# A change to a kernel

A Trainium2 kernel in raw Bass. Each change is traced through the code before it is run; then its result is given, and at the end why.

## The inputs

From the reference program:

~~~python
D_MODEL = 1024
BATCH = 1
SEQ = 1024
DEPTH = 2
DEC_BATCH = 8
DEC_SEQ = 8
PAST_LEN = 1024
PAGE_SIZE = 128
H_A = 4
DH_A = D_MODEL // 8
W_A = H_A * DH_A
CHUNK_A = 64
DH = 64
ROT_DIM = DH // 4
ROPE_THETA = 500000.0
BLK = 128
DIL_WINDOWS = (128, 512, 2048)
DIL_RATES = (1, 4, 16)
N_DIL = 3
H_B = D_MODEL // (2 * DH)
W_B = H_B * DH
H_C = D_MODEL // DH
KV_C = 2
WIN_C = 128
D_FF = 4 * D_MODEL
N_AB = (DEPTH + 1) // 2
N_C = DEPTH // 2
ALPHA = (2.0 * DEPTH) ** 0.25
BETA = (8.0 * DEPTH) ** -0.25
LN_EPS = 1e-5
IN_AB = 4 * W_A + 2 * H_A + 3 * N_DIL * W_B
OUT_AB = W_A + W_B
IN_C = (H_C + 2 * KV_C) * DH
OUT_C = H_C * DH
kernel_name = 'hybrid_mlstm_dilated_swa_decoder_step'
_drawn_inputs = setup_inputs
def setup_inputs(seed: int = 0) -> dict:
    key = jax.random.key(seed)
    ks = jax.random.split(key, 24)
    def nrm(k, shape, scale):
        return jax.random.normal(k, shape, jnp.float32) * scale
    b_gate = jnp.concatenate([nrm(ks[10], (N_AB, H_A), 0.1),
                              jnp.linspace(3.0, 6.0, H_A, dtype=jnp.float32)[None, :] + nrm(ks[11], (N_AB, H_A), 0.1)], axis=-1)
    return {
        'x_prompt': nrm(ks[0], (BATCH, SEQ, D_MODEL), 1.0),
        'x_sample': nrm(ks[1], (DEC_BATCH, DEC_SEQ, D_MODEL), 1.0),
        'state_mlstm_C': nrm(ks[2], (N_AB, DEC_BATCH, H_A, DH_A, DH_A), DH_A ** -0.5),
        'state_mlstm_n': nrm(ks[3], (N_AB, DEC_BATCH, H_A, DH_A), 0.5),
        'state_mlstm_m': nrm(ks[4], (N_AB, DEC_BATCH, H_A), 1.0),
        'cache_dil1_kv': nrm(ks[5], (N_AB, DEC_BATCH, min(DIL_WINDOWS[0], PAST_LEN), 2, H_B, DH), 1.0),
        'cache_dil2_kv': nrm(ks[6], (N_AB, DEC_BATCH, min(DIL_WINDOWS[1], PAST_LEN), 2, H_B, DH), 1.0),
        'cache_dil3_kv': nrm(ks[7], (N_AB, DEC_BATCH, min(DIL_WINDOWS[2], PAST_LEN), 2, H_B, DH), 1.0),
        'cache_swa_kv': nrm(ks[8], (N_C, DEC_BATCH, min(WIN_C, PAST_LEN), 2, KV_C, DH), 1.0),
        'w_in_ab': nrm(ks[9], (N_AB, D_MODEL, IN_AB), D_MODEL ** -0.5),
        'b_gate_ab': b_gate,
        'w_out_ab': nrm(ks[12], (N_AB, OUT_AB, D_MODEL), BETA * OUT_AB ** -0.5),
        'w_in_c': nrm(ks[13], (N_C, D_MODEL, IN_C), D_MODEL ** -0.5),
        'sinks_c': nrm(ks[14], (N_C, H_C), 0.5),
        'w_out_c': nrm(ks[15], (N_C, OUT_C, D_MODEL), BETA * OUT_C ** -0.5),
        'ln1_g': 1.0 + nrm(ks[16], (DEPTH, D_MODEL), 0.05),
        'ln1_b': nrm(ks[17], (DEPTH, D_MODEL), 0.02),
        'ln2_g': 1.0 + nrm(ks[18], (DEPTH, D_MODEL), 0.05),
        'ln2_b': nrm(ks[19], (DEPTH, D_MODEL), 0.02),
        'w_up': nrm(ks[20], (DEPTH, D_MODEL, D_FF), D_MODEL ** -0.5),
        'w_down': nrm(ks[21], (DEPTH, D_FF, D_MODEL), BETA * D_FF ** -0.5),
    }
def setup_inputs(seed=0):
    import zlib
    import numpy as np
    out = dict(_drawn_inputs(seed))
    spreads = {}
    factors = {'sinks_c': 8.0}
    for name, (base, spread) in spreads.items():
        noise = np.random.default_rng([zlib.crc32(name.encode()), seed]).standard_normal(out[name].shape)
        drawn = base * np.exp(spread * noise) if base else spread * noise
        out[name] = __import__('jax').numpy.asarray(drawn.astype(out[name].dtype))
    for name, factor in factors.items():
        out[name] = (out[name] * factor).astype(out[name].dtype)
    return out
~~~

## The kernel

This version passes the check below. Parts that the changes do not touch are left out, as marked.

~~~python
from contextlib import ExitStack
import numpy as np
import concourse.bass as bass
from concourse import mybir
F32 = mybir.dt.float32
F32R = mybir.dt.float32r
ALU = mybir.AluOpType
ACT = mybir.ActivationFunctionType
AX = mybir.AxisListType
P = 128
D = 1024
KT = D // P
SEQ = 1024
NT = SEQ // P
BD, TD = 8, 8
NS = BD * TD
# ... lines 17 to 19 left out
HB, DH = 8, 64
WB = HB * DH
NG = 3
# ... lines 23 to 30 left out
SCALE = DH ** -0.5
NEG = -1e30
# ... lines 33 to 60 left out
    sel = np.zeros((P, HA * P))
# ... lines 62 to 91 left out
    at, cols = {}, 0
# ... lines 93 to 98 left out
class Count:
    def __init__(self, sem, per=1, credit=0, pre=0):
        self.sem, self.per, self.credit, self.pre = sem, per, credit, pre
    def done(self, n, c=0, back=0):
        return n * self.per + (self.credit + self.pre + c + 1 - back)
def hold(eng):
    eng.nop(nofuse=True)
# ... lines 106 to 156 left out
    cst = env["cst"]
    ident = cst("ident")
    with ExitStack() as ctx:
        def sb(nm, shape):
            return ctx.enter_context(nc.sbuf_tensor(f"{name}_{nm}", shape, F32))
        def ps(nm):
            return ctx.enter_context(nc.psum_tensor(f"{name}_{nm}", [P, 512], F32))
        def sem(nm):
            return env["sems"].enter_context(nc.semaphore(f"{name}_{nm}"))
# ... lines 166 to 170 left out
        kT = [sb(f"kT{i}", [P, UT, P]) for i in range(2)]
        VW = ZW - QW - KW
        vb = [sb(f"vb{i}", [P, VW]) for i in range(2)]
        prob = sb("prob", [P, H, NK])
        pT = sb("pT", [P, PAIRS, 4 if prev else 2, P])
        osb = [sb(f"o{i}", [P, H * DH + 2 * H]) for i in range(2)]
        nmx = sb("nmx", [P, H])
# ... lines 178 to 183 left out
            rden = sb("rden", [P, H])
        mask_odd = cst(cfg["mask"])
        ps_z = [ps(f"ps_z{i}") for i in range(2)]
        ps_t = [ps(f"ps_t{i}") for i in range(2)]
        ps_s = [ps(f"ps_s{i}") for i in range(2)]
        ps_o = [ps(f"ps_o{i}") for i in range(H * DH // 512)]
# ... lines 190 to 194 left out
        t_full = Count(sem("t_full"), U, pre=2)
        t_free = Count(sem("t_free"), U, pre=2, credit=2)
        z_full = Count(sem("z_full"), NCH)
        z_free = Count(sem("z_free"), NCH, credit=2)
        s_full = Count(sem("s_full"), PAIRS)
        s_free = Count(sem("s_free"), PAIRS, credit=2)
        max_ready = Count(sem("max_ready"), H // 4)
# ... lines 202 to 206 left out
        o_full = Count(sem("o_full"), 1, credit=1)
        o_free = Count(sem("o_free"), 1, credit=1)
# ... lines 209 to 401 left out
            def link(ins):
                steps[0] += 1
                ins.then_inc(dve_step, 1)
                dve.wait_ge(dve_step, base[0] + steps[0])
# ... lines 406 to 487 left out
def mlstm(nc, env, cfg):
# ... lines 489 to 491 left out
    W, w_sems, cst = cfg["w"], cfg["w_sems"], env["cst"]
    ident, sel, ones = cst("ident"), cst("sel"), cst("ones")
    KSCALE = DA ** -0.5
    with ExitStack() as ctx:
        def sb(nm, shape):
            return ctx.enter_context(nc.sbuf_tensor(f"m_{nm}", shape, F32))
        def sem(nm):
            return env["sems"].enter_context(nc.semaphore(f"m_{nm}"))
# ... lines 500 to 507 left out
        kT = sb("kT", [P, HA, P])
# ... lines 509 to 514 left out
        cols = sb("cols", [P, P])
# ... lines 516 to 529 left out
        t_full, t_free = Count(sem("t_full"), U, pre=2), Count(sem("t_free"), U, pre=2, credit=2)
        z_full, z_free = Count(sem("z_full"), NCH), Count(sem("z_free"), NCH, credit=2)
        abs_ready, log_ready, z_ready = (Count(sem(s)) for s in ("abs_ready", "log_ready", "z_ready"))
        rows_ready, d_full, s_full = (Count(sem(s)) for s in ("rows_ready", "d_full", "s_full"))
# ... lines 534 to 543 left out
        ps_t = [ps(f"ps_t{i}") for i in range(2)]
        ps_s, ps_d, ps_o, ps_m = ps("ps_s"), ps("ps_d"), ps("ps_o"), ps("ps_m")
        def head(t, h, w=P):
            return t[:, h * w:(h + 1) * w]
        def tbank(par, c):
            return ps_t[(par * U + c) % 2] if c >= 0 else ps_t[c % 2]
        with nc.Block() as block:
# ... lines 551 to 583 left out
            def _(pe):
                def x_transposes(n, c, i_next, par):
                    pe.wait_ge(x_loaded[par], 16 * (i_next + 1))
                    for half in range(2):
                        bank = tbank(par ^ 1, c + half) if c >= 0 else ps_t[half]
# ... lines 589 to 647 left out
            def _(act):
# ... lines 649 to 651 left out
                def x_out(n, c, par):
                    for half in range(2):
                        bank = tbank(par ^ 1, c + half) if c >= 0 else ps_t[half]
# ... lines 655 to 706 left out
            def _(dve):
                steps, base = [0], [0]
                def link(ins):
                    steps[0] += 1
                    ins.then_inc(dve_step, 1)
                    dve.wait_ge(dve_step, base[0] + steps[0])
                def z_out(n, par, chunks):
                    for c in chunks:
                        dve.wait_ge(z_full.sem, z_full.done(n, c))
                        src = ps_z[(par * NCH + c) % 2][:, 0:widths[c]]
# ... lines 717 to 737 left out
                per_pair = 2 * 12
# ... lines 739 to 795 left out
        mlstm_sample(nc, env, cfg, dict(z=z[0], logs=logs[0], qT=qT, kT=kT, sb=sb, sem=sem, ctx=ctx))
def mlstm_sample(nc, env, cfg, m):
    z, logs, qT, kT, sb, sem, ctx = (m[k] for k in ("z", "logs", "qT", "kT", "sb", "sem", "ctx"))
    cst = env["cst"]
    ident, sel, ones, blk = cst("ident"), cst("sel"), cst("ones"), cst("blk")
# ... lines 801 to 808 left out
    cols = sb("s_cols", [NS, P])
# ... lines 810 to 820 left out
    loaded, cleared, stored = sem("s_loaded"), sem("s_cleared"), sem("s_stored")
    qk_full, qk_out, rows_out, scanned, d_full = (sem(f"s_{x}") for x in ("qk_full", "qk_out", "rows_out", "scanned", "d_full"))
    cols_out, ecol_out, il_out, masked, w_out, sw_out = (sem(f"s_{x}") for x in ("cols_out", "ecol_out", "il_out", "masked", "w_out", "sw_out"))
    kw_out, vb_out, qn_out, inter_full, inter_out, n_full = (sem(f"s_{x}") for x in ("kw_out", "vb_out", "qn_out", "inter_full", "inter_out", "n_full"))
    num_out, back_full, sig_out, c_full, c_out, ga_out, nn_out, step = (sem(f"s_{x}") for x in ("num_out", "back_full", "sig_out", "c_full", "c_out", "ga_out", "nn_out", "step"))
    A, B, S, Dm, X, Y, N, M = (ctx.enter_context(nc.psum_tensor(f"m_s_ps{i}", [P, 512], F32)) for i in range(8))
    with nc.Block() as block:
# ... lines 828 to 863 left out
        def _(pe):
# ... lines 865 to 895 left out
            last.then_inc(n_full, 1)
# ... lines 897 to 910 left out
        def _(act):
            act.wait_ge(qk_full, 1)
            nc.scalar.copy(lrow[:, :], B[0:HA, 0:NS])
            nc.scalar.copy(frow[:, :], B[32:32 + HA, 0:NS]).then_inc(rows_out, 1)
            nc.scalar.copy(qT[:, :, 0:NS], A[:, 0:HA * NS].rearrange("p (h t) -> p h t", t=NS))
            nc.scalar.copy(kT[:, :, 0:NS], A[:, HA * NS:2 * HA * NS].rearrange("p (h t) -> p h t", t=NS)).then_inc(qk_out, 1)
            nc.scalar.activation(sig[:, :], z[0:NS, 3 * WA:4 * WA], ACT.Exp, scale=-1.0).then_inc(sig_out, 1)
            act.wait_ge(d_full, 1)
            nc.scalar.copy(cols[:, :], X[0:NS, 0:P]).then_inc(cols_out, 1)
            nc.scalar.activation(il[:, :], M[:, 0:HA * BD], ACT.Exp).then_inc(il_out, 1)
# ... lines 921 to 923 left out
            nc.scalar.activation(ecol[:, 2 * HA:3 * HA], cols[:, 96:96 + HA], ACT.Exp).then_inc(ecol_out, 1)
# ... lines 925 to 929 left out
            nc.scalar.copy(inter[:, :, 0:NS], Y[:, 0:HA * NS].rearrange("p (h t) -> p h t", t=NS)).then_inc(inter_out, 1)
            act.wait_ge(n_full, 1)
            nc.scalar.copy(num_in[:, :], N[0:NS, :]).then_inc(num_out, 1)
        @block.vector
        def _(dve):
            count = [0]
            def link(ins):
                count[0] += 1
                ins.then_inc(step, 1)
                dve.wait_ge(step, count[0])
            def by_seq(t):
                return t.rearrange("p (b t) -> p b t", t=TD)
            dve.wait_ge(loaded, 16 * (HA + 5))
# ... lines 943 to 954 left out
            dve.tensor_tensor(by_seq(rows[32:32 + HA, 0:NS]), by_seq(urow[:, :]), end.broadcast_to([HA, BD, TD]), ALU.add)
            dve.tensor_tensor(by_seq(rows[96:96 + HA, 0:NS]), by_seq(rrow[:, :]),
                              m0[:, :].rearrange("h (b o) -> h b o", o=1).broadcast_to([HA, BD, TD]), ALU.add)
            link(dve.tensor_tensor(ial[:, :].rearrange("h (b o) -> h b o", o=1), end, m0[:, :].rearrange("h (b o) -> h b o", o=1), ALU.add))
            dve.tensor_tensor(ild[:, :, :], ident[0:HA, 0:HA].rearrange("h (g o) -> h g o", o=1).broadcast_to([HA, HA, BD]),
                              ial[:, :].rearrange("h (o b) -> h o b", o=1).broadcast_to([HA, HA, BD]), ALU.mult)\
                .then_inc(scanned, 1)
            dve.wait_ge(d_full, 1)
            dve.tensor_tensor(wt[:, :, :], Dm[0:NS, 0:HA * NS].rearrange("p (h t) -> p h t", t=NS),
                              cst("m_sampleT")[0:NS, :].rearrange("p (o t) -> p o t", o=1).broadcast_to([NS, HA, NS]),
# ... lines 965 to 969 left out
            for h in range(HA):
                last = dve.tensor_tensor(by_seq(qn[:, h, :]), by_seq(qT[:, h, 0:NS]),
                                         n0[:, h, :].rearrange("p (b o) -> p b o", o=1).broadcast_to([P, BD, TD]), ALU.mult)
# ... lines 973 to 975 left out
            link(dve.reciprocal(sig[:, :], sig[:, :]))
# ... lines 977 to 985 left out
            dve.reciprocal(nq[:, 2 * HA:3 * HA], nq[:, 0:HA])
            for h in range(HA):
                c = slice(h * P, (h + 1) * P)
                last = dve.scalar_tensor_tensor(out=num[:, c], in0=A[0:NS, c], scalar=ecol[:, 2 * HA + h:2 * HA + h + 1],
                                                in1=num_in[:, c], op0=ALU.mult, op1=ALU.add)
            link(last)
            for h in range(HA):
                c = slice(h * P, (h + 1) * P)
                last = dve.scalar_tensor_tensor(out=ga[:, c], in0=num[:, c], scalar=nq[:, 2 * HA + h:2 * HA + h + 1],
                                                in1=sig[:, c], op0=ALU.mult, op1=ALU.mult)
            last.then_inc(ga_out, 1)
            dve.wait_ge(il_out, 1)
            for u in range(2 * HA):
                h, half = u // 2, u % 2
                dve.wait_ge(c_full, u + 1)
                for q in range(4):
                    b = 4 * half + q
                    last = dve.scalar_tensor_tensor(out=C0[:, b // 2, b % 2, h, :], in0=C0[:, b // 2, b % 2, h, :],
                                                    scalar=il[:, h * BD + b:h * BD + b + 1],
                                                    in1=(B, X)[u % 2][:, q * DA:(q + 1) * DA], op0=ALU.mult, op1=ALU.add)
                last.then_inc(c_out, 1)
            n_all = n0[:, :, :].rearrange("p h b -> p (h b)")
            link(dve.tensor_tensor(n_all, n_all, il[:, :], ALU.mult))
            dve.tensor_tensor(n_all, n_all, M[:, 64:64 + HA * BD], ALU.add).then_inc(nn_out, 1)
@own_semaphores
def sample_attention(nc, env, cfg):
    cst = env["cst"]
    ident = cst("ident")
    NB = 9
    ROWS = HB * TD
    KEYS = NB * P + NG * TD
    with ExitStack() as ctx:
        def sb(nm, shape):
            return ctx.enter_context(nc.sbuf_tensor(f"s_{nm}", shape, F32))
        def ps(nm):
            return ctx.enter_context(nc.psum_tensor(f"s_{nm}", [P, 512], F32))
        def sem(nm):
            return env["sems"].enter_context(nc.semaphore(f"sa_{nm}"))
        kv = [sb(f"kv{i}", [P, NB, 2 * WB]) for i in range(2)]
        new = [sb(f"new{i}", [TD, 3, NG, WB]) for i in range(2)]
        qk_new = sb("qk_new", [P, 2, NG * 4, TD])
        qblk = sb("qblk", [P, NG, 4, ROWS])
        kT = [sb(f"kT{i}", [P, 4, P]) for i in range(2)]
        prob = sb("prob", [ROWS, KEYS])
        mx = sb("mx", [ROWS, 4])
        nmx = sb("nmx", [ROWS, 1])
        den = sb("den", [ROWS, 1])
# ... lines 1033 to 1054 stand in the diff
                def load(i, par):
# ... lines 1056 to 1074 stand in the diff
                with sp.Fori(0, BD // 2 - 1) as i:
                    for par in range(2):
# ... lines 1077 to 1173 stand in the diff
                def link(ins):
# ... lines 1175 to 1212 stand in the diff
    ident = cst("ident")
    KV, G = KVC * DH, HC // KVC
    KEYS = P + TD
    Q, HB4 = BD * P // 512, 512 // P
    with ExitStack() as ctx:
        def sb(nm, shape):
            return ctx.enter_context(nc.sbuf_tensor(f"w_{nm}", shape, F32))
        def ps(nm):
            return ctx.enter_context(nc.psum_tensor(f"w_{nm}", [P, 512], F32))
        def sem(nm):
            return env["sems"].enter_context(nc.semaphore(f"ws_{nm}"))
        kv = sb("kv", [P, BD, 2 * KV])
        new = sb("new", [NS, (HC + 2 * KVC) * DH])
        qT = sb("qT", [P, BD, HC, TD])
        kT = sb("kT", [P, BD, P])
        knT = sb("knT", [P, NS])
        prob = sb("prob", [P, BD, KEYS])
        pn = sb("pn", [P, BD * (NS + TD)])
        mx, nmx, den, sk = (sb(x, [P, BD]) for x in ("mx", "nmx", "den", "sk"))
        sinkc = sb("sinkc", [P, 1])
        pT = sb("pT", [P, BD, P])
        pnT = sb("pnT", [NS, BD, P])
        ob = sb("ob", [P, BD, DH])
        ps_q, ps_n, ps_sn = ps("ps_q"), ps("ps_n"), ps("ps_sn")
        ps_k = [ps(f"ps_k{i}") for i in range(Q)]
        ps_s = [ps(f"ps_s{i}") for i in range(Q)]
        kv_loaded, new_loaded, sink_loaded, cleared, step, stored = (
            sem(x) for x in ("kv_loaded", "new_loaded", "sink_loaded", "cleared", "step", "stored"))
        q_full, q_out, k_full, k_out, s_full, nmx_ready, e_done, pn_ready, pt_full, pt_out, o_full, ob_ready = (
            sem(x) for x in ("q_full", "q_out", "k_full", "k_out", "s_full", "nmx_ready", "e_done", "pn_ready", "pt_full",
                             "pt_out", "o_full", "ob_ready"))
        def blocks(bank, w=P):
            return bank[:, :].rearrange("p (b w) -> p b w", w=w)
        def seqs(i):
            return slice(i * HB4, (i + 1) * HB4)
        with nc.Block() as block:
            @block.sync
            def _(sp):
                sp.dma_start(new[:, :], cfg["zs"]).then_inc(new_loaded, 16)
                sp.dma_start(kv[:, :, :], cfg["cache"].rearrange("b s x h d -> s b (x h d)")).then_inc(kv_loaded, 16)
                for h in range(HC):
                    sp.dma_start(sinkc[h * TD:(h + 1) * TD, :], cfg["sinks"][:, h:h + 1].to_broadcast([TD, 1])).then_inc(sink_loaded, 16)
                sp.wait_ge(ob_ready, 2 * Q)
                out = cfg["out"].rearrange("(b t) (h d) -> h t b d", t=TD, d=DH)
                for h in range(HC):
                    sp.dma_start(out[h], ob[h * TD:(h + 1) * TD, :, :]).then_inc(stored, 16)
                sp.wait_ge(stored, 16 * HC)
# ... lines 1260 to 1264 left out
            def _(pe):
                pe.wait_ge(new_loaded, 16)
                for j in range(HC // 2):
                    last = pe.transpose(ps_q[:, j * NS:(j + 1) * NS], new[:, j * P:(j + 1) * P], ident[0:NS, 0:NS])
                last.then_inc(q_full, 1)
                pe.transpose(ps_n[:, 0:NS], new[:, HC * DH:HC * DH + KV], ident[0:NS, 0:NS]).then_inc(k_full, 1)
                pe.wait_ge(kv_loaded, 16)
                for b in range(BD):
                    last = pe.transpose(blocks(ps_k[b // HB4])[:, b % HB4, :], kv[:, b, 0:KV], ident)
# ... lines 1274 to 1276 left out
                for b in range(BD):
# ... lines 1278 to 1285 left out
                    last = pe.matmul(blocks(ps_s[b // HB4])[:, b % HB4, :], qt, kT[:, b, :], start=True, stop=True)
                    if b % HB4 == HB4 - 1:
                        last.then_inc(s_full, 1)
                for b in range(BD):
                    pe.wait_ge(e_done, b + 1)
# ... lines 1291 to 1294 left out
                for b in range(BD):
                    bank = (ps_q, ps_n)[b // HB4]
# ... lines 1297 to 1300 left out
                for b in range(BD):
# ... lines 1302 to 1304 left out
                    if b % HB4 == HB4 - 1:
                        last.then_inc(o_full, 1)
            @block.scalar
            def _(act):
                act.wait_ge(k_full, 1)
                nc.scalar.copy(knT[:, :], ps_n[:, 0:NS]).then_inc(k_out, 1)
                for i in range(Q):
                    act.wait_ge(k_full, 2 + i)
                    nc.scalar.copy(kT[:, seqs(i), :], blocks(ps_k[i])).then_inc(k_out, 1)
                act.wait_ge(nmx_ready, 1)
                for b in range(BD):
                    nc.scalar.activation(prob[:, b, :], prob[:, b, :], ACT.Exp, bias=nmx[:, b:b + 1], scale=SCALE,
                                         accum_out=den[:, b:b + 1]).then_inc(e_done, 1)
                nc.scalar.activation(sk[:, :], sk[:, :], ACT.Exp).then_inc(e_done, 1)
                for i in range(Q):
                    act.wait_ge(pt_full, i + 1)
                    nc.scalar.copy(pT[:, seqs(i), :], blocks(ps_k[i])).then_inc(pt_out, 1)
                for i, bank in enumerate((ps_q, ps_n)):
                    act.wait_ge(pt_full, Q + i + 1)
                    nc.scalar.copy(pnT[:, seqs(i), :], bank[0:NS, :].rearrange("p (b w) -> p b w", w=P)).then_inc(pt_out, 1)
            @block.vector
            def _(dve):
                steps = [0]
                def link(ins):
                    steps[0] += 1
                    ins.then_inc(step, 1)
                    dve.wait_ge(step, steps[0])
# ... lines 1332 to 1336 left out
                for a in range(KVC):
                    for two in range(2):
                        src = heads[two * DH:(two + 1) * DH, :, a * G // 2:(a + 1) * G // 2, :]
# ... lines 1340 to 1343 left out
                for i in range(Q):
                    dve.wait_ge(s_full, i + 1)
# ... lines 1346 to 1354 left out
                dve.tensor_tensor(sk[:, :], sinkc[:, :].broadcast_to([P, BD]), mx[:, :], ALU.subtract).then_inc(nmx_ready, 1)
                dve.wait_ge(e_done, BD + 1)
                dve.tensor_copy(pn[:, :].rearrange("p (b w) -> p b w", w=NS + TD)[:, :, 0:TD], prob[:, :, P:KEYS]).then_inc(pn_ready, 1)
                link(dve.tensor_tensor(den[:, :], den[:, :], sk[:, :], ALU.add))
                link(dve.reciprocal(den[:, :], den[:, :]))
                for i in range(Q):
                    dve.wait_ge(o_full, i + 1)
                    for a in range(KVC):
                        rows = slice(a * G * TD, (a + 1) * G * TD)
                        dve.tensor_tensor(ob[rows, seqs(i), :], blocks(ps_s[i])[rows, :, a * DH:(a + 1) * DH],
                                          wide(den[rows, seqs(i)], DH), ALU.mult).then_inc(ob_ready, 1)
def layer_norm(nc, dve, link, t, rows, y, ln_ready, rstd_ready, n, normed, normed_sem):
    for half in range(2):
        last = dve.bn_stats(t["stats"][0:rows, half, :], y[:, half * 512:(half + 1) * 512])
# ... lines 1369 to 1379 left out
LN_LINKS = 6
# ... lines 1381 to 1390 left out
def output_projection(nc, env, name, cfg):
    cst, merge, W = env["cst"], cfg["merge"], cfg["w"]
    ident = cst("ident")
    with ExitStack() as ctx:
        def sb(nm, shape, dt=F32):
            return ctx.enter_context(nc.sbuf_tensor(f"{name}_{nm}", shape, dt))
        def ps(nm):
            return ctx.enter_context(nc.psum_tensor(f"{name}_{nm}", [P, 512], F32))
        def sem(nm):
            return env["sems"].enter_context(nc.semaphore(f"{name}_{nm}"))
# ... lines 1401 to 1412 left out
        ps_t = [ps(f"ps_t{i}") for i in range(2)]
# ... lines 1414 to 1416 left out
        stored = [sem(f"stored{i}") for i in range(2)]
# ... lines 1418 to 1421 left out
        t_full, t_free = Count(sem("t_full"), 2), Count(sem("t_free"), 2, credit=2)
# ... lines 1423 to 1425 left out
        with nc.Block() as block:
            @block.sync
            def _(sp):
                def ahead(t, i, par, pairs):
                    return row_tiles(t[2 * P * pairs:SEQ], 1, i, par)[0]
# ... lines 1431 to 1444 left out
                def store(i, par, n):
                    sp.wait_ge(out_ready.sem, out_ready.done(n))
                    hold(sp)
                    sp.dma_start(row_tiles(cfg["out"][0:SEQ, :], 1, i, par)[0], yn[par][:, :]).then_inc(stored[par], 16)
# ... lines 1449 to 1563 left out
            def _(dve):
                MERGE_LINKS = 7 if merge else 0
                steps, base, per_pair = [0], [0], 2 * (MERGE_LINKS + LN_LINKS + 1)
                def link(ins):
                    steps[0] += 1
                    ins.then_inc(step, 1)
                    dve.wait_ge(step, base[0] + steps[0])
                def merge_tile(n, par, i_n):
# ... lines 1572 to 1574 left out
                    mx = og[par][:, :, WB:WB + HB]
# ... lines 1576 to 1619 left out
                per_pair = before + 2 * LN_LINKS
# ... lines 1621 to 1639 left out
def mlp(nc, env, name, cfg):
    cst = env["cst"]
    ident = cst("ident")
# ... lines 1643 to 1646 left out
    with ExitStack() as ctx:
        def sb(nm, shape, dt=F32):
            return ctx.enter_context(nc.sbuf_tensor(f"{name}_{nm}", shape, dt))
        def ps(nm):
            return ctx.enter_context(nc.psum_tensor(f"{name}_{nm}", [P, 512], F32))
        def sem(nm):
            return env["sems"].enter_context(nc.semaphore(f"{name}_{nm}"))
# ... lines 1654 to 1666 left out
        stored = [sem(f"stored{i}") for i in range(2)]
        up_loaded, dn_loaded = sem("up_loaded"), sem("dn_loaded")
        gb_loaded, step, cleared = sem("gb_loaded"), sem("step"), sem("cleared")
        t_full, t_free, x_split, scaled = sem("t_full"), sem("t_free"), sem("x_split"), sem("scaled")
# ... lines 1671 to 1826 left out
                def link(ins):
                    steps[0] += 1
                    ins.then_inc(step, 1)
                    dve.wait_ge(step, steps[0])
# ... lines 1831 to 1889 left out
        def sem(nm):
            return ctx.enter_context(nc.semaphore(nm))
# ... lines 1892 to 1894 left out
        def cst(nm, DRAM=False):
            c0, w = CONST_AT[nm]
            return (a["const"] if DRAM else consts)[:, c0:c0 + w]
        og = [dram(f"og{g}", (SEQ, SROW)) for g in range(NG)]
        zs = dram("zs", (NS, 3 * NG * WB))
# ... lines 1900 to 1905 left out
        env = {"cst": cst, "sems": ctx, "const_loaded": const_loaded}
        w_sems = {}
        def load_columns(eng, slot, name, ranges, src, chunks=None):
# ... lines 1909 to 1964 left out
                kv_tiles=("last", "odd", "all")[g], kv_rows=kv_rows, spread=spread, store_sample=store_sample,
# ... lines 1966 to 2046 left out
~~~

## The check

Each version is built for the chip and then run in the instruction-level simulator with its race detector on. The run must end, and the outputs must be finite and agree with the reference within bounds. A version can fail by a data race, a semaphore race, a deadlock, NaN or inf, wrong values, a read of memory that it has not written, or a refusal by the build. The simulator fills memory that was never written with NaN and refuses most reads of bytes that still belong to an earlier tile. The race detector takes semaphore waits and drains, with what follows from them, as order. Queue order serves between TensorE's matmuls and transposes, except in the row-tile case below; on another engine it does not order a compute instruction's write after an earlier compute instruction's read, whatever the distance. It also counts as data races, when nothing orders them, two engines on one PSUM bank and 32-partition quadrant, reads included; two matmuls from different row tiles of one tiling mode into one bank and quadrant; and two Pool instructions in which different Q7 cores both read or both write the same 16 partitions, the cores being counted from each operand's start partition. A wait on an engine's compute instruction covers its earlier compute instructions. Most reads of SBUF or PSUM bytes last written under another tensor's name are refused, padding included.

## Change 1, to the kernel above

~~~diff
--- before.py
+++ after.py
@@ -1033,22 +1033,27 @@
         rden = sb("rden", [ROWS, 1])
         pT = sb("pT", [P, NB, ROWS])
         pTn = sb("pTn", [TD, NG, ROWS])
-        sel = sb("sel", [ROWS, HB, DH])
-        ob = [sb(f"ob{i}", [ROWS, DH]) for i in range(2)]
-        ob_raw = sb("ob_raw", [ROWS, DH])
+        rdiag = sb("rdiag", [ROWS, ROWS])
+        oT = sb("oT", [P, 4, BD, TD])
+        ob = sb("ob", [NS, 4, P])
         ps_n = ps("ps_n")
         ps_t = [ps("ps_t0"), ps("ps_t1")]
         ps_s = [ps(f"ps_s{i}") for i in range(3)]
         ps_o = ps("ps_o")
-        loaded = [sem(f"loaded{i}") for i in range(2)]
-        stored = [sem(f"stored{i}") for i in range(2)]
+        loaded = [[sem(f"loaded{g}_{i}") for i in range(2)] for g in range(NG)]
+        AMT = (32, 16, 32)
         TU = NB + 4
-        t_full, t_free = Count(sem("t_full"), TU), Count(sem("t_free"), TU, credit=2)
-        n_full, q_ready, s_full, e_done, o_full, o_free, ob_ready, max_ready = (
-            Count(sem(x)) for x in ("n_full", "q_ready", "s_full", "e_done", "o_full", "o_free", "ob_ready", "max_ready"))
+        NEXT = NB - 1
+        t_full, t_free = Count(sem("t_full"), TU, pre=1), Count(sem("t_free"), TU, credit=2, pre=1)
+        n_full, q_ready, s_full, e_done, o_full, r_ready, max_ready = (
+            Count(sem(x)) for x in ("n_full", "q_ready", "s_full", "e_done", "o_full", "r_ready", "max_ready"))
         n_out, step = Count(sem("n_out")), sem("step")
-        o_free = Count(o_free.sem, 1, credit=1)
-        AMT = 16 * 5
+        max_ready, o_free = Count(max_ready.sem, 1, credit=1), Count(sem("o_free"), 1, credit=1)
+        out_full, ob_ready, stored = sem("out_full"), sem("ob_ready"), sem("stored")
+        def tbank(par, c):
+            return ps_t[(par * TU + c + 1) % 2]
+        def kslot(par, c):
+            return kT[(par * TU + c) % 2]
         with nc.Block() as block:
             @block.sync
             def _(sp):
@@ -1056,19 +1061,14 @@
                     def seq(t):
                         return t.rearrange("(b two) s x h d -> two b s (x h d)", two=2)[par, i]
                     c1, c2, c3 = (seq(c) for c in cfg["caches"])
-                    sp.dma_start(kv[par][:, 0, :], c1).then_inc(loaded[par], 16)
-                    sp.dma_start(kv[par][:, 1:5, :], c2.rearrange("(p j) c -> p j c", j=4)).then_inc(loaded[par], 16)
+                    sp.dma_start(new[par][:, :, :, :],
+                                 cfg["zs"].rearrange("(b two t) (j g c) -> two b t j g c", two=2, t=TD, j=3, g=NG)[par, i])\
+                        .then_inc(loaded[0][par], 16)
+                    sp.dma_start(kv[par][:, 0, :], c1).then_inc(loaded[0][par], 16)
+                    sp.dma_start(kv[par][:, 1:5, :], c2.rearrange("(p j) c -> p j c", j=4)).then_inc(loaded[1][par], 16)
                     c3 = c3.rearrange("(p a j) c -> a p j c", a=4, j=4)
                     for a in range(2):
-                        sp.dma_start(kv[par][64 * a:64 * a + 64, 5:9, :], c3[a]).then_inc(loaded[par], 16)
-                    sp.dma_start(new[par][:, :, :, :],
-                                 cfg["zs"].rearrange("(b two t) (j g c) -> two b t j g c", two=2, t=TD, j=3, g=NG)[par, i])\
-                        .then_inc(loaded[par], 16)
-                def store(i, par, n):
-                    sp.wait_ge(ob_ready.sem, ob_ready.done(n))
-                    out = cfg["out"].rearrange("(b two t) (h d) -> two b h t d", two=2, t=TD, d=DH)[par, i]
-                    for h in range(HB):
-                        sp.dma_start(out[h], ob[par][h * TD:(h + 1) * TD, :]).then_inc(stored[par], 16)
+                        sp.dma_start(kv[par][64 * a:64 * a + 64, 5:9, :], c3[a]).then_inc(loaded[2][par], 16)
                 load(0, 0)
                 load(0, 1)
                 cfg["prefetch"](sp)
@@ -1077,97 +1077,133 @@
                         n = 2 * i + par
                         sp.wait_ge(o_full.sem, o_full.done(n))
                         load(i + 1, par)
-                        store(i, par, n)
-                for par in range(2):
-                    store(BD // 2 - 1, par, BD - 2 + par)
-                for par in range(2):
-                    sp.wait_ge(stored[par], 16 * HB * (BD // 2 + 1))
+                sp.wait_ge(ob_ready, 1)
+                sp.dma_start(cfg["out"], ob[:, :, :].rearrange("p u d -> p (u d)")).then_inc(stored, 16)
+                sp.wait_ge(stored, 16)
             @block.tensor
             def _(pe):
-                with pe.Fori(0, BD // 2) as i:
-                    for par in range(2):
-                        n = 2 * i + par
-                        pe.wait_ge(loaded[par], AMT * (i + 1))
-                        pe.wait_ge(o_free.sem, o_free.done(n, back=1))
-                        hold(pe)
-                        for kind in range(2):
-                            for g in range(NG):
-                                for u in range(4):
-                                    c = (kind * NG * 4 + g * 4 + u) * TD
-                                    last = pe.transpose(ps_n[:, c:c + TD], new[par][:, kind, g, u * P:(u + 1) * P], ident[0:TD, 0:TD])
-                        last.then_inc(n_full.sem, 1)
-                        def block_transposes(c):
-                            pe.wait_ge(t_free.sem, t_free.done(n, c, back=2))
-                            for u in range(4):
-                                last = pe.transpose(ps_t[(par * TU + c) % 2][:, u * P:(u + 1) * P],
-                                                    kv[par][:, c, u * P:(u + 1) * P], ident)
-                            last.then_inc(t_full.sem, 1)
-                        def group(c):
-                            return 0 if c == 0 else (1 if c < 5 else 2)
-                        block_transposes(0)
-                        for c in range(NB):
-                            if c + 1 < NB:
-                                block_transposes(c + 1)
-                            if c == 0:
-                                pe.wait_ge(q_ready.sem, q_ready.done(n))
-                            pe.wait_ge(t_free.sem, t_free.done(n, c))
-                            for u in range(4):
-                                pe.matmul(ps_s[c // 4][0:ROWS, (c % 4) * P:(c % 4 + 1) * P], qblk[:, group(c), u, :],
-                                          kT[(par * TU + c) % 2][:, u, :], start=(u == 0), stop=(u == 3))
+                def block_transposes(n, par, i, c, use):
+                    for g, first in enumerate((0, 1, 5)):
+                        if c == first:
+                            pe.wait_ge(loaded[g][par], AMT[g] * (i + 1))
+                    pe.wait_ge(t_free.sem, t_free.done(n, use, back=2))
+                    hold(pe)
+                    for u in range(4):
+                        last = pe.transpose(tbank(par, use)[:, u * P:(u + 1) * P],
+                                            kv[par][:, c, u * P:(u + 1) * P], ident)
+                    last.then_inc(t_full.sem, 1)
+                def ahead(n, par, i, use_par):
+                    pe.wait_ge(loaded[0][par], AMT[0] * (i + 1))
+                    hold(pe)
+                    for kind in range(2):
                         for g in range(NG):
                             for u in range(4):
-                                last = pe.matmul(ps_s[2][0:ROWS, P + g * TD:P + (g + 1) * TD], qblk[:, g, u, :],
-                                                 qk_new[:, 1, g * 4 + u, :], start=(u == 0), stop=(u == 3))
-                        last.then_inc(s_full.sem, 1)
-                        pe.wait_ge(e_done.sem, e_done.done(n))
-                        for t, (a, b) in enumerate(((0, 4), (4, 8), (8, 9))):
-                            pe.wait_ge(t_free.sem, t_free.done(n, NB + t, back=2))
-                            hold(pe)
-                            bank = ps_t[(par * TU + NB + t) % 2]
-                            for c in range(a, b):
-                                last = pe.transpose(bank[:, (c - a) * ROWS:(c - a + 1) * ROWS], prob[:, c * P:(c + 1) * P],
-                                                    ident[0:ROWS, 0:ROWS])
-                            last.then_inc(t_full.sem, 1)
-                        pe.wait_ge(t_free.sem, t_free.done(n, NB + 3, back=2))
+                                c = (kind * NG * 4 + g * 4 + u) * TD
+                                last = pe.transpose(ps_n[:, c:c + TD], new[par][:, kind, g, u * P:(u + 1) * P], ident[0:TD, 0:TD])
+                    last.then_inc(n_full.sem, 1)
+                    pe.wait_ge(t_free.sem, t_free.done(n, NEXT, back=2) if n is not None else 2)
+                    hold(pe)
+                    for u in range(4):
+                        last = pe.transpose(tbank(use_par, NEXT if n is not None else -1)[:, u * P:(u + 1) * P],
+                                            kv[par][:, 0, u * P:(u + 1) * P], ident)
+                    last.then_inc(t_full.sem, 1)
+                def group(c):
+                    return 0 if c == 0 else (1 if c < 5 else 2)
+                def attend(n, par, i, last_one):
+                    first_p = NB - last_one
+                    pe.wait_ge(q_ready.sem, q_ready.done(n))
+                    pe.wait_ge(max_ready.sem, max_ready.done(n, back=1))
+                    for c in range(NB):
+                        if c + 1 < NB:
+                            block_transposes(n, par, i, c + 1, c)
+                        pe.wait_ge(t_free.sem, t_free.done(n, c - 1))
                         hold(pe)
+                        for u in range(4):
+                            pe.matmul(ps_s[c // 4][0:ROWS, (c % 4) * P:(c % 4 + 1) * P], qblk[:, group(c), u, :],
+                                      kslot(par, c)[:, u, :], start=(u == 0), stop=(u == 3))
+                    for g in range(NG):
+                        for u in range(4):
+                            last = pe.matmul(ps_s[2][0:ROWS, P + g * TD:P + (g + 1) * TD], qblk[:, g, u, :],
+                                             qk_new[:, 1, g * 4 + u, :], start=(u == 0), stop=(u == 3))
+                    last.then_inc(s_full.sem, 1)
+                    if not last_one:
+                        ahead(n, par ^ 1, i + par, par)
+                    pe.wait_ge(r_ready.sem, r_ready.done(n))
+                    for t, (a, b) in enumerate(((0, 4), (4, 8), (8, 9))):
+                        pe.wait_ge(t_free.sem, t_free.done(n, first_p + t, back=2))
+                        hold(pe)
+                        bank = tbank(par, first_p + t)
+                        for c in range(a, b):
+                            last = pe.matmul(bank[:, (c - a) * ROWS:(c - a + 1) * ROWS], prob[:, c * P:(c + 1) * P],
+                                             rdiag[:, :], start=True, stop=True)
+                        last.then_inc(t_full.sem, 1)
+                    pe.wait_ge(t_free.sem, t_free.done(n, first_p + 3, back=2))
+                    hold(pe)
+                    for g in range(NG):
+                        last = pe.matmul(tbank(par, first_p + 3)[0:TD, g * ROWS:(g + 1) * ROWS],
+                                         prob[:, NB * P + g * TD:NB * P + (g + 1) * TD], rdiag[:, :], start=True, stop=True)
+                    last.then_inc(t_full.sem, 1)
+                    pe.wait_ge(o_free.sem, o_free.done(n, back=1))
+                    pe.wait_ge(t_free.sem, t_free.done(n, first_p + 3))
+                    hold(pe)
+                    for u in range(4):
+                        cols = slice(u * 2 * TD, (u + 1) * 2 * TD)
+                        for c in range(NB):
+                            pe.matmul(ps_o[:, cols], kv[par][:, c, WB + u * P:WB + (u + 1) * P], pT[:, c, cols],
+                                      start=(c == 0), stop=False)
                         for g in range(NG):
-                            last = pe.transpose(ps_t[(par * TU + NB + 3) % 2][0:TD, g * ROWS:(g + 1) * ROWS],
-                                                prob[:, NB * P + g * TD:NB * P + (g + 1) * TD], ident[0:ROWS, 0:ROWS])
-                        last.then_inc(t_full.sem, 1)
-                        pe.wait_ge(t_free.sem, t_free.done(n, NB + 3))
-                        for c in range(NB):
-                            pe.matmul(ps_o[0:ROWS, :], pT[:, c, :], kv[par][:, c, WB:2 * WB], start=(c == 0), stop=False)
-                        for g in range(NG):
-                            last = pe.matmul(ps_o[0:ROWS, :], pTn[:, g, :], new[par][:, 2, g, :], start=False, stop=(g == NG - 1))
-                        last.then_inc(o_full.sem, 1)
+                            last = pe.matmul(ps_o[:, cols], new[par][:, 2, g, u * P:(u + 1) * P], pTn[:, g, cols],
+                                             start=False, stop=(g == NG - 1))
+                    last.then_inc(o_full.sem, 1)
+                ahead(None, 0, 0, 0)
+                with pe.Fori(0, BD // 2 - 1) as i:
+                    for par in range(2):
+                        attend(2 * i + par, par, i, False)
+                for par in range(2):
+                    attend(BD - 2 + par, par, BD // 2 - 1, par == 1)
+                pe.wait_ge(o_free.sem, o_free.done(BD - 1))
+                for u in range(4):
+                    last = pe.transpose(ps_n[0:NS, u * P:(u + 1) * P], oT[:, u, :, :].rearrange("p b t -> p (b t)"), ident)
+                last.then_inc(out_full, 1)
             @block.scalar
             def _(act):
-                with act.Fori(0, BD // 2) as i:
+                def keys_out(n, use, par, slot):
+                    act.wait_ge(t_full.sem, t_full.done(n, use) if n is not None else 1)
+                    nc.scalar.copy(slot[:, :, :].rearrange("p u t -> p (u t)"), tbank(par, use)[:, :]).then_inc(t_free.sem, 1)
+                def new_out(n):
+                    act.wait_ge(n_full.sem, n_full.done(n))
+                    nc.scalar.copy(qk_new[:, :, :, :].rearrange("p a b t -> p (a b t)"), ps_n[:, 0:2 * NG * 4 * TD])\
+                        .then_inc(n_out.sem, 1)
+                def attend(n, par, last_one):
+                    first_p = NB - last_one
+                    for c in range(1, NB):
+                        keys_out(n, c - 1, par, kslot(par, c))
+                    if not last_one:
+                        new_out(n + 1)
+                        keys_out(n, NEXT, par, kslot(par ^ 1, 0))
+                    act.wait_ge(max_ready.sem, max_ready.done(n))
+                    nc.scalar.activation(prob[:, :], prob[:, :], ACT.Exp, bias=nmx[:, :], scale=SCALE, accum_out=den[:, :])\
+                        .then_inc(e_done.sem, 1)
+                    for t, (a, b) in enumerate(((0, 4), (4, 8), (8, 9))):
+                        act.wait_ge(t_full.sem, t_full.done(n, first_p + t))
+                        nc.scalar.copy(pT[:, a:b, :].rearrange("p c r -> p (c r)"), tbank(par, first_p + t)[:, 0:(b - a) * ROWS])\
+                            .then_inc(t_free.sem, 1)
+                    act.wait_ge(t_full.sem, t_full.done(n, first_p + 3))
+                    nc.scalar.copy(pTn[:, :, :].rearrange("p c r -> p (c r)"), tbank(par, first_p + 3)[0:TD, 0:NG * ROWS])\
+                        .then_inc(t_free.sem, 1)
+                new_out(0)
+                keys_out(None, -1, 0, kslot(0, 0))
+                with act.Fori(0, BD // 2 - 1) as i:
                     for par in range(2):
-                        n = 2 * i + par
-                        act.wait_ge(n_full.sem, n_full.done(n))
-                        nc.scalar.copy(qk_new[:, :, :, :].rearrange("p a b t -> p (a b t)"), ps_n[:, 0:2 * NG * 4 * TD])\
-                            .then_inc(n_out.sem, 1)
-                        for c in range(NB):
-                            act.wait_ge(t_full.sem, t_full.done(n, c))
-                            nc.scalar.copy(kT[(par * TU + c) % 2][:, :, :].rearrange("p u t -> p (u t)"), ps_t[(par * TU + c) % 2][:, :])\
-                                .then_inc(t_free.sem, 1)
-                        act.wait_ge(max_ready.sem, max_ready.done(n))
-                        nc.scalar.activation(prob[:, :], prob[:, :], ACT.Exp, bias=nmx[:, :], scale=SCALE, accum_out=den[:, :])\
-                            .then_inc(e_done.sem, 1)
-                        for t, (a, b) in enumerate(((0, 4), (4, 8), (8, 9))):
-                            act.wait_ge(t_full.sem, t_full.done(n, NB + t))
-                            nc.scalar.copy(pT[:, a:b, :].rearrange("p c r -> p (c r)"), ps_t[(par * TU + NB + t) % 2][:, 0:(b - a) * ROWS])\
-                                .then_inc(t_free.sem, 1)
-                        act.wait_ge(t_full.sem, t_full.done(n, NB + 3))
-                        nc.scalar.copy(pTn[:, :, :].rearrange("p c r -> p (c r)"), ps_t[(par * TU + NB + 3) % 2][0:TD, 0:NG * ROWS])\
-                            .then_inc(t_free.sem, 1)
+                        attend(2 * i + par, par, False)
+                for par in range(2):
+                    attend(BD - 2 + par, par, par == 1)
+                act.wait_ge(out_full, 1)
+                nc.scalar.copy(ob[:, :, :].rearrange("p u d -> p (u d)"), ps_n[0:NS, :]).then_inc(ob_ready, 1)
             @block.gpsimd
             def _(pool):
-                for c, k in ((t_free, 2), (o_free, 1)):
+                for c, k in ((t_free, 2), (o_free, 1), (max_ready, 1)):
                     pool.sem_inc(c.sem, k)
-                for par in range(2):
-                    pool.sem_inc(stored[par], 16 * HB)
             @block.vector
             def _(dve):
                 steps, base, per_pair = [0], [0], 2 * 3
@@ -1175,38 +1211,49 @@
                     steps[0] += 1
                     ins.then_inc(step, 1)
                     dve.wait_ge(step, base[0] + steps[0])
-                with dve.Fori(0, BD // 2) as i:
+                def spread_q(n):
+                    dve.wait_ge(n_out.sem, n_out.done(n))
+                    for g in range(NG):
+                        for u in range(4):
+                            last = dve.tensor_tensor(
+                                qblk[:, g, u, :].rearrange("p (h t) -> p h t", t=TD),
+                                qk_new[:, 0, g * 4 + u, :].rearrange("p (o t) -> p o t", o=1).broadcast_to([P, HB, TD]),
+                                cst("headsel").rearrange("p (u h t) -> p u h t", u=4, h=HB)[:, u, :, :], ALU.mult)
+                    last.then_inc(q_ready.sem, 1)
+                def attend(n, i, par, last_one):
+                    dve.wait_ge(s_full.sem, s_full.done(n))
+                    hold(dve)
+                    for t, (a, w) in enumerate(((0, 512), (512, 512), (1024, KEYS - 1024))):
+                        last = dve.tensor_tensor_reduce(out=prob[:, a:a + w], in0=ps_s[t][0:ROWS, 0:w],
+                                                        in1=cst("m_samp")[0:ROWS, a:a + w], scale=1.0, scalar=NEG,
+                                                        op0=ALU.add, op1=ALU.max, accum_out=mx[:, t:t + 1])
+                    link(last)
+                    link(dve.tensor_reduce(mx[:, 3:4], mx[:, 0:3], AX.X, ALU.max))
+                    dve.tensor_scalar(nmx[:, :], mx[:, 3:4], -SCALE, None, ALU.mult).then_inc(max_ready.sem, 1)
+                    if not last_one:
+                        spread_q(n + 1)
+                    dve.wait_ge(e_done.sem, e_done.done(n))
+                    link(dve.reciprocal(rden[:, :], den[:, :]))
+                    dve.tensor_scalar(rdiag[:, :], ident[0:ROWS, 0:ROWS], rden[:, :], None, ALU.mult).then_inc(r_ready.sem, 1)
+                    dve.wait_ge(o_full.sem, o_full.done(n))
+                    src = ps_o[:, 0:ROWS].rearrange("p (u two t) -> p u two t", two=2, t=TD)
+                    for two in range(2):
+                        half = slice(two * DH, (two + 1) * DH)
+                        last = dve.tensor_copy(out_slot(i, par)[half], src[half, :, two, :])
+                    last.then_inc(o_free.sem, 1)
+                def out_slot(i, par):
+                    if isinstance(i, int):
+                        return oT[:, :, 2 * i + par, :]
+                    return oT[:, :, bass.ds(2 * i + par, 1), :].rearrange("p u o t -> p (u o) t")
+                spread_q(0)
+                with dve.Fori(0, BD // 2 - 1) as i:
+                    base[0], steps[0] = i * per_pair, 0
                     for par in range(2):
-                        n = 2 * i + par
-                        if par == 0:
-                            base[0], steps[0] = i * per_pair, 0
-                        dve.wait_ge(n_out.sem, n_out.done(n))
-                        for g in range(NG):
-                            for u in range(4):
-                                last = dve.tensor_tensor(
-                                    qblk[:, g, u, :].rearrange("p (h t) -> p h t", t=TD),
-                                    qk_new[:, 0, g * 4 + u, :].rearrange("p (o t) -> p o t", o=1).broadcast_to([P, HB, TD]),
-                                    cst("headsel").rearrange("p (u h t) -> p u h t", u=4, h=HB)[:, u, :, :], ALU.mult)
-                        last.then_inc(q_ready.sem, 1)
-                        dve.wait_ge(s_full.sem, s_full.done(n))
-                        hold(dve)
-                        for t, (a, w) in enumerate(((0, 512), (512, 512), (1024, KEYS - 1024))):
-                            last = dve.tensor_tensor_reduce(out=prob[:, a:a + w], in0=ps_s[t][0:ROWS, 0:w],
-                                                            in1=cst("m_samp")[0:ROWS, a:a + w], scale=1.0, scalar=NEG,
-                                                            op0=ALU.add, op1=ALU.max, accum_out=mx[:, t:t + 1])
-                        link(last)
-                        link(dve.tensor_reduce(mx[:, 3:4], mx[:, 0:3], AX.X, ALU.max))
-                        dve.tensor_scalar(nmx[:, :], mx[:, 3:4], -SCALE, None, ALU.mult).then_inc(max_ready.sem, 1)
-                        dve.wait_ge(o_full.sem, o_full.done(n))
-                        dve.wait_ge(stored[par], 16 * HB * (i + 1))
-                        dve.reciprocal(rden[:, :], den[:, :])
-                        dve.tensor_tensor(sel[:, :, :], ps_o[0:ROWS, :].rearrange("p (h d) -> p h d", d=DH),
-                                               cst("diag")[0:ROWS, :].rearrange("p (h o) -> p h o", o=1).broadcast_to([ROWS, HB, DH]),
-                                               ALU.mult).then_inc(o_free.sem, 1)
-                        dve.wait_ge(o_free.sem, o_free.done(n))
-                        link(dve.tensor_reduce(ob_raw[:, :], sel[:, :, :].rearrange("p h d -> p d h"), AX.X, ALU.add))
-                        dve.tensor_scalar(ob[par][:, :], ob_raw[:, :], rden[:, :], None, ALU.mult).then_inc(ob_ready.sem, 1)
-                assert steps[0] == per_pair
+                        attend(2 * i + par, i, par, False)
+                    assert steps[0] == per_pair
+                base[0], steps[0] = (BD // 2 - 1) * per_pair, 0
+                for par in range(2):
+                    attend(BD - 2 + par, BD // 2 - 1, par, par == 1)
 @own_semaphores
 def swa_sample(nc, env, cfg):
     cst = env["cst"]
~~~

### Trace

1. Hunks in order.
- Buffers: `sel`, two old `ob` and `ob_raw` go. `rdiag` [64,64], `oT` [128,4,8,8] and `ob` [64,4,128] come.
- Semaphores: `loaded` becomes six (3 groups × 2 parities) with `AMT = (32, 16, 32)`. `t_full` and `t_free` get `pre=1`, `max_ready` gets a credit of 1, and `r_ready`, `out_full` are new. `tbank` and `kslot` are new index functions.
- SP: `new` is loaded first, the loads are split by group, and one final store remains.
- PE: the next sequence's `ps_n` and first key block are transposed ahead. Probabilities are transposed by a matmul with `rdiag`. The output is formed transposed in `ps_o[:, 0:64]`, and a last transpose goes to `ps_n`.
- ACT, Pool, DVE: rewritten to match, with `spread_q` moved ahead and `oT` written per sequence.

2. Counts. `t_full.done(n,c)` = 13n+c+2 and `t_free.done(n,c)` = 13n+c+4. The prologue is use -1: PE waits `t_free` 2, which only Pool's credit can supply, and raises `t_full` to 1. ACT waits 1 and raises `t_free` to 3. At n=0 the uses are 0..7 (keys 1..8), 8 (NEXT) and 9..12 (probabilities), so `t_full` ends at 14. At n=1, use 0 is event 15, and `done(1,0)` = 15. At n=7 `first_p` = 8, so the uses are 0..11 on both engines; `done(7,11)` = 104 = 1 + 7·13 + 12. The counts agree at both ends.

3. Does a PSUM bank get overwritten too soon? `tbank(par, c)` = (13par+c+1)%2: use -1 is bank 0, use 0 bank 1, use 12 bank 1, and at n=1 use 0 is (14)%2 = bank 0, so they alternate. Reusing a bank waits `back=2`. At n=0, use 1 waits 3, the copy of use -1. NEXT waits 10, the copy of use 6, same bank. Use 0 at n=1 waits 15, the copy of use 11. These waits close it.

4. `kT` slots. Key c reads `kT[(13par+c)%2]`. The c=0 matmul at n=0 waits `done(0,-1)` = 3, satisfied by the prologue copy into slot 0. ACT overwrites slot 0 with key 2 after `t_full` 3, an increment on transposes issued after matmul c=0, and a wait on a PE instruction covers earlier ones. NEXT writes slot 1 after `t_full` 10, past matmul c=7. At n=1, c=0 reads `kT[1]` and waits 16, i.e. credit 2 plus 14 copies, all finished. Ordered.

5. Are `ps_n`, `qk_new` and `qblk` replaced while in use? `ahead` in attend n writes `ps_n`; PE has already passed `q_ready.done(n)`, which DVE raises after `n_out` n. `new_out(n+1)` waits `n_full` n+2, on PE transposes after the new-key matmuls that read `qk_new[:,1]`; the `q_ready` wait covers DVE's reads of `qk_new[:,0]`. `spread_q(n+1)` waits `n_out` and so follows every `qblk` matmul of n. Nothing is exposed.

6. `ps_s` can now be rewritten early. PE waits `max_ready.done(n, back=1)` = n+1. At n=0 that is Pool's credit; at n=1 it is 2, on DVE's `nmx` instruction, later than its three `ps_s` reads. ACT waits n+2, which needs both the credit and DVE's own increment, so no different increment can meet it.

7. `prob`, `den`, `rdiag`. PE no longer waits `e_done`. DVE waits it, links the reciprocal, writes `rdiag` and raises `r_ready`; PE waits that, which also covers ACT's exponential. `prob` and `rdiag` of n+1 are written after DVE's `o_full.done(n)`, past all PE reads. `den` is rewritten after `max_ready` n+1, later in DVE than the reciprocal. DVE's rewrite of `rden` follows two links of the next attend, which cover its earlier read. `nmx` is rewritten after `e_done` of n. The 3 links per attend give 6 = `per_pair`; the tail base is 18.

8. Loads. Group 0 has two DMAs (32), group 1 one (16), group 2 two (32). `ahead(n, par^1, i+par, par)` at par=1 waits `32*(i+2)` for parity 0, which SP loads after `o_full` of 2i, already raised. Blocks 1 and 5 wait their own groups. Could a later load fill an earlier wait? It is issued only after `o_full` of the same parity, beyond every earlier wait. SP's three trips plus the prologue supply four loads per parity.

9. Cycle search at n=0: PE finishes scores, `ahead` needs `loaded[0][1]` and copies through use 6. ACT copies keys, then new queries and NEXT, then waits `max_ready`. DVE raises `max_ready` before waiting `n_out` 2. ACT then gives `e_done`, DVE `r_ready`, ACT the pT copies, PE `o_full`, DVE `o_free`. There is no cycle. At the end PE waits `o_free` 9 = 1+8.

10. Values. `prob.T @ rdiag` gives [128,64] columns scaled by 1/den of their row; the four-block bank uses 256 columns. For u, lhsT is V heads 2u and 2u+1 ([128,128]) and rhs columns are u*16..u*16+15, rows h*8+t. The kept parts are partitions two*64+d with column block `two`, as `src[half, :, two, :]` takes. Groups run one u at a time, so a later `start` clears no open sum. The transpose of `oT[:, u]` gives row b*8+t and column u*128+p, the old layout of `(b two t) (h d)`.

11. Operands and first reads. Every `oT` slot is written: 0..5 in the loop, 6 and 7 after. `ob` reads `ps_n[0:64, 0:512]`, all four blocks written. Matmul operands all start at partition 0; the DVE copies start at 0 or 64 on both sides, 4-byte. All PSUM readers are ACT or DVE. `ps_o` follows `o_free`. ACT rewrites `pT` after a `t_full` issued past the previous output matmuls.

12. Build. `"p u o t -> p (u o) t"` merges a size-1 dimension on a `bass.ds` slice with stride 64 for u; geometrically this is sound, while the builder's view of it is not printed. Per partition, 2048+512+256 B leave and 256+1024+2048 B come: +512 B, and the full total cannot be formed. Semaphores rise by 4.

13. Forecast: no fault was found. The riskiest new access is the early score write into `ps_s`, closed by `max_ready.done(n, back=1)`; next is the dynamic `oT` slice. The version should pass.

Verdict before the run: it passes the check (chance of passing: 84 in 100).

### Result

The version passed the check.

## Why change 1 passed

A near version deadlocked:

~~~text
DeadlockException: Deadlock detected!
simulate(): machine quiescent with 12 timeline(s) still parked — deadlock:
  Core 0: PE waits for ACT, ACT waits for PE.
  The program has branches, so an instruction said to be still to come may never run.
  Core 0: PE is stuck at I-4939 (EventSemaphore, just before kernel.py:1136): sa_t_free (Sem253) is 102 and must be >= 103. ACT I-5194 (TensorCopy, kernel.py:1187) would add 1, but ACT is stuck at it; 3 more instructions would add to it.
[cut]
~~~

From that version to this one:

~~~diff
--- before.py
+++ after.py
@@ -1111,4 +1111,5 @@
                     return 0 if c == 0 else (1 if c < 5 else 2)
                 def attend(n, par, i, last_one):
+                    first_p = NB - last_one
                     pe.wait_ge(q_ready.sem, q_ready.done(n))
                     pe.wait_ge(max_ready.sem, max_ready.done(n, back=1))
@@ -1130,19 +1131,19 @@
                     pe.wait_ge(r_ready.sem, r_ready.done(n))
                     for t, (a, b) in enumerate(((0, 4), (4, 8), (8, 9))):
-                        pe.wait_ge(t_free.sem, t_free.done(n, NB + t, back=2))
+                        pe.wait_ge(t_free.sem, t_free.done(n, first_p + t, back=2))
                         hold(pe)
-                        bank = tbank(par, NB + t)
+                        bank = tbank(par, first_p + t)
                         for c in range(a, b):
                             last = pe.matmul(bank[:, (c - a) * ROWS:(c - a + 1) * ROWS], prob[:, c * P:(c + 1) * P],
                                              rdiag[:, :], start=True, stop=True)
                         last.then_inc(t_full.sem, 1)
-                    pe.wait_ge(t_free.sem, t_free.done(n, NB + 3, back=2))
+                    pe.wait_ge(t_free.sem, t_free.done(n, first_p + 3, back=2))
                     hold(pe)
                     for g in range(NG):
-                        last = pe.matmul(tbank(par, NB + 3)[0:TD, g * ROWS:(g + 1) * ROWS],
+                        last = pe.matmul(tbank(par, first_p + 3)[0:TD, g * ROWS:(g + 1) * ROWS],
                                          prob[:, NB * P + g * TD:NB * P + (g + 1) * TD], rdiag[:, :], start=True, stop=True)
                     last.then_inc(t_full.sem, 1)
                     pe.wait_ge(o_free.sem, o_free.done(n, back=1))
-                    pe.wait_ge(t_free.sem, t_free.done(n, NB + 3))
+                    pe.wait_ge(t_free.sem, t_free.done(n, first_p + 3))
                     hold(pe)
                     for u in range(4):
@@ -1175,4 +1176,5 @@
                         .then_inc(n_out.sem, 1)
                 def attend(n, par, last_one):
+                    first_p = NB - last_one
                     for c in range(1, NB):
                         keys_out(n, c - 1, par, kslot(par, c))
@@ -1184,9 +1186,9 @@
                         .then_inc(e_done.sem, 1)
                     for t, (a, b) in enumerate(((0, 4), (4, 8), (8, 9))):
-                        act.wait_ge(t_full.sem, t_full.done(n, NB + t))
-                        nc.scalar.copy(pT[:, a:b, :].rearrange("p c r -> p (c r)"), tbank(par, NB + t)[:, 0:(b - a) * ROWS])\
+                        act.wait_ge(t_full.sem, t_full.done(n, first_p + t))
+                        nc.scalar.copy(pT[:, a:b, :].rearrange("p c r -> p (c r)"), tbank(par, first_p + t)[:, 0:(b - a) * ROWS])\
                             .then_inc(t_free.sem, 1)
-                    act.wait_ge(t_full.sem, t_full.done(n, NB + 3))
-                    nc.scalar.copy(pTn[:, :, :].rearrange("p c r -> p (c r)"), tbank(par, NB + 3)[0:TD, 0:NG * ROWS])\
+                    act.wait_ge(t_full.sem, t_full.done(n, first_p + 3))
+                    nc.scalar.copy(pTn[:, :, :].rearrange("p c r -> p (c r)"), tbank(par, first_p + 3)[0:TD, 0:NG * ROWS])\
                         .then_inc(t_free.sem, 1)
                 new_out(0)
~~~

The tightest place is the last sequence. With `last_one` true there is no `ahead` on PE and no `keys_out(n, NEXT, ...)` on ACT, so event 8 never happens. `first_p = NB - last_one` moves the probability events from 9..12 to 8..11 on both engines.

The code decides it: `done` counts must equal real increments. Before these events at n=7, `t_full` is 1 + 91 + 8 = 100, and `t_free` peaks at 2 + 1 + 91 + 8 = 102.

The near version used `NB + t`. PE's first wait, `t_free.done(7, 9, back=2)` = 102, passed and raised `t_full` to 101. ACT waited for `t_full.done(7, 9)` = 102, and PE's next wait asked `t_free` for 103. The message shows that wait ("is 102 and must be >= 103") with ACT parked at a TensorCopy, likely the first `pT` copy.

Here ACT waits for `t_full.done(7, 8)` = 101, which PE supplies. PE's second wait is 102, already met. The last wait, `t_free.done(7, 11)` = 106, equals 2 + 1 + 91 + 12. `tbank(par, first_p + t)` keeps the banks alternating: event 7 at par 1 is bank 1 and event 8 is bank 0.

On a chip. No chip run of this version is shown, and a pass in the simulator leaves that open.

The trace in hindsight. The forecast was right. Step 2 decided it: it took n=7 with `first_p` = 8 and found `done(7,11)` = 104 = 1 + 7·13 + 12, exactly the count the near version missed. Step 9 ran the cycle search at n=0 only, so the tail rests on step 2.

Step 12 is false in "Semaphores rise by 4". The printed names go from 16 to 21, a rise of 5: `loaded` +4, `stored` -1, `r_ready` +1, `out_full` +1.

The result settles step 12's open doubts: the `bass.ds` slice with `"p u o t -> p (u o) t"` was accepted and the space sufficed. It also fits the closures of steps 3 to 8, including the early `ps_s` write that step 13 ranked first.

To carry over. When work ahead is skipped for the last item of a loop that numbers events as n times a fixed count, recount both engines' increments and waits for that item, and check that the bank index follows the same shifted number.
